# RMS-norm statistics moved from per-chunk PE accumulation to a GpSimd fp32 accumulator, with the scratch layout, PSUM bank rotation, pool-mixer staging and replica DMAs rearranged to match

A Trainium2 kernel in raw Bass for eight cores, reviewed for correctness before it was run.

## The reference

~~~python
import jax, jax.numpy as jnp
from jax import lax
import numpy as np
D_MODEL = 2048
BATCH = 4
SEQ = 2048
DEPTH = 2
DEC_BATCH = 128
DEC_SEQ = 1
PAST_LEN = 16384
PAGE_SIZE = 128
HEAD_DIM = 128
POOL_WIDTH = D_MODEL // 4
POOL_WINDOWS = (2, 4, 8, 16)
POOL_GW = POOL_WIDTH // len(POOL_WINDOWS)
POOL_BUF = max(POOL_WINDOWS) - 1
CONV_WIDTH = (D_MODEL - POOL_WIDTH) // 2
CONF_K = 31
SC_WIDTH = D_MODEL - POOL_WIDTH - CONV_WIDTH
SC_K = 3
FFN_K = 3
D_FF = ((8 * D_MODEL // 3 + 255) // 256) * 256
PLE_DIM = 256
IN_COLS = POOL_WIDTH + 2 * CONV_WIDTH + 3 * SC_WIDTH
EPS = 1e-6
kernel_name = "hybrid_pool_conformer_shortconv_decoder_step"
def rmsnorm(x, g):
    xf = x.astype(jnp.float32)
    y = xf * lax.rsqrt(jnp.mean(xf * xf, axis=-1, keepdims=True) + EPS)
    return (y * g.astype(jnp.float32)).astype(x.dtype)
def layernorm(x, g, b):
    xf = x.astype(jnp.float32)
    mu = jnp.mean(xf, axis=-1, keepdims=True)
    var = jnp.mean(jnp.square(xf - mu), axis=-1, keepdims=True)
    y = (xf - mu) * lax.rsqrt(var + EPS) * g.astype(jnp.float32) + b.astype(jnp.float32)
    return y.astype(x.dtype)
def causal_dwconv(buf, x, w):
    k = w.shape[0]
    xp = jnp.concatenate([buf.astype(x.dtype), x], axis=1)
    y = lax.conv_general_dilated(
        xp, w.astype(x.dtype)[:, None, :], window_strides=(1,), padding='VALID',
        dimension_numbers=('NWC', 'WIO', 'NWC'), feature_group_count=x.shape[-1])
    return y, xp[:, -(k - 1):]
def pool_mixer(u, buf, start, w_pool, scale):
    b, s, c = u.shape
    cat = jnp.concatenate([buf.astype(u.dtype), u], axis=1)
    cs = jnp.cumsum(cat.astype(jnp.float32), axis=1)
    cs = jnp.concatenate([jnp.zeros((b, 1, c), jnp.float32), cs], axis=1)
    pos = start + jnp.arange(s, dtype=jnp.int32)
    means = []
    for g, w in enumerate(POOL_WINDOWS):
        sl = slice(g * POOL_GW, (g + 1) * POOL_GW)
        wsum = cs[:, POOL_BUF + 1:, sl] - cs[:, POOL_BUF + 1 - w:POOL_BUF + 1 - w + s, sl]
        cnt = jnp.minimum(w, pos + 1).astype(jnp.float32)[None, :, None]
        means.append(wsum / cnt)
    d = (jnp.concatenate(means, axis=-1) - u.astype(jnp.float32)).astype(u.dtype)
    d = d.reshape(b, s, len(POOL_WINDOWS), POOL_GW)
    y = jnp.einsum('bsgc,gcd->bsgd', d, w_pool).reshape(b, s, c) * scale
    return y, cat[:, -POOL_BUF:]
def trunk_layer(h, p_i, st_pool, st_conf, st_sc, st_ffn, start,
                norm_mix, w_in, w_pool, pool_scale, conf_dw, conf_dw_b, conf_ln_g, conf_ln_b,
                conf_pw, conf_pw_b, sc_conv, w_out, norm_ffn, w_up, ffn_conv, w_down,
                norm_ple, ple_gate, ple_proj):
    hn = rmsnorm(h, norm_mix)
    z = hn @ w_in
    o = 0
    u_a = z[..., o:o + POOL_WIDTH]; o += POOL_WIDTH
    glu_a = z[..., o:o + CONV_WIDTH]; o += CONV_WIDTH
    glu_b = z[..., o:o + CONV_WIDTH]; o += CONV_WIDTH
    sc_b = z[..., o:o + SC_WIDTH]; o += SC_WIDTH
    sc_c = z[..., o:o + SC_WIDTH]; o += SC_WIDTH
    sc_h = z[..., o:o + SC_WIDTH]
    y_a, new_pool = pool_mixer(u_a, st_pool, start, w_pool, pool_scale)
    g = glu_a * jax.nn.sigmoid(glu_b)
    cb, new_conf = causal_dwconv(st_conf, g, conf_dw)
    cb = layernorm(cb + conf_dw_b, conf_ln_g, conf_ln_b)
    y_b = jax.nn.silu(cb) @ conf_pw + conf_pw_b
    v = sc_c * sc_h
    cv, new_sc = causal_dwconv(st_sc, v, sc_conv)
    y_c = sc_b * cv
    h = h + jnp.concatenate([y_a, y_b, y_c], axis=-1) @ w_out
    hn = rmsnorm(h, norm_ffn)
    up = hn @ w_up
    upc, new_ffn = causal_dwconv(st_ffn, up, ffn_conv)
    h = h + (jax.nn.silu(upc[..., :D_FF]) * upc[..., D_FF:]) @ w_down
    gate = jax.nn.sigmoid(rmsnorm(h, norm_ple) @ ple_gate)
    h = h + (p_i @ ple_proj) * gate
    return h, new_pool, new_conf, new_sc, new_ffn
def setup_inputs(seed: int = 0) -> dict:
    key = jax.random.key(seed)
    ks = jax.random.split(key, 32)
    f = jnp.float32
    nrm = lambda k, shape, s: jax.random.normal(k, shape, f) * s
    return {
        "x_prompt": nrm(ks[0], (BATCH, SEQ, D_MODEL), 1.0),
        "x_sample": nrm(ks[1], (DEC_BATCH, DEC_SEQ, D_MODEL), 1.0),
        "p_prompt": nrm(ks[2], (DEPTH, BATCH, SEQ, PLE_DIM), 1.0),
        "p_sample": nrm(ks[3], (DEPTH, DEC_BATCH, DEC_SEQ, PLE_DIM), 1.0),
        "state_pool": nrm(ks[4], (DEPTH, DEC_BATCH, POOL_BUF, POOL_WIDTH), 1.0),
        "state_conf": nrm(ks[5], (DEPTH, DEC_BATCH, CONF_K - 1, CONV_WIDTH), 0.5),
        "state_sc": nrm(ks[6], (DEPTH, DEC_BATCH, SC_K - 1, SC_WIDTH), 0.5),
        "state_ffn": nrm(ks[7], (DEPTH, DEC_BATCH, FFN_K - 1, 2 * D_FF), 1.0),
        "norm_mix": 1.0 + nrm(ks[8], (DEPTH, D_MODEL), 0.02),
        "w_in": nrm(ks[9], (DEPTH, D_MODEL, IN_COLS), D_MODEL ** -0.5),
        "w_pool": nrm(ks[10], (DEPTH, len(POOL_WINDOWS), POOL_GW, POOL_GW), POOL_GW ** -0.5),
        "pool_scale": 1.0 + nrm(ks[11], (DEPTH, POOL_WIDTH), 0.02),
        "conf_dw": nrm(ks[12], (DEPTH, CONF_K, CONV_WIDTH), CONF_K ** -0.5),
        "conf_dw_b": nrm(ks[13], (DEPTH, CONV_WIDTH), 0.02),
        "conf_ln_g": 1.0 + nrm(ks[14], (DEPTH, CONV_WIDTH), 0.02),
        "conf_ln_b": nrm(ks[15], (DEPTH, CONV_WIDTH), 0.02),
        "conf_pw": nrm(ks[16], (DEPTH, CONV_WIDTH, CONV_WIDTH), CONV_WIDTH ** -0.5),
        "conf_pw_b": nrm(ks[17], (DEPTH, CONV_WIDTH), 0.02),
        "sc_conv": nrm(ks[18], (DEPTH, SC_K, SC_WIDTH), SC_K ** -0.5),
        "w_out": nrm(ks[19], (DEPTH, D_MODEL, D_MODEL), D_MODEL ** -0.5),
        "norm_ffn": 1.0 + nrm(ks[20], (DEPTH, D_MODEL), 0.02),
        "w_up": nrm(ks[21], (DEPTH, D_MODEL, 2 * D_FF), D_MODEL ** -0.5),
        "ffn_conv": nrm(ks[22], (DEPTH, FFN_K, 2 * D_FF), FFN_K ** -0.5),
        "w_down": nrm(ks[23], (DEPTH, D_FF, D_MODEL), D_FF ** -0.5),
        "norm_ple": 1.0 + nrm(ks[24], (DEPTH, D_MODEL), 0.02),
        "ple_gate": nrm(ks[25], (DEPTH, D_MODEL, D_MODEL), D_MODEL ** -0.5),
        "ple_proj": nrm(ks[26], (DEPTH, PLE_DIM, D_MODEL), PLE_DIM ** -0.5),
        "norm_final": 1.0 + nrm(ks[27], (D_MODEL,), 0.02),
    }
def reference(x_prompt, x_sample, p_prompt, p_sample, state_pool, state_conf, state_sc, state_ffn,
              norm_mix, w_in, w_pool, pool_scale, conf_dw, conf_dw_b, conf_ln_g, conf_ln_b,
              conf_pw, conf_pw_b, sc_conv, w_out, norm_ffn, w_up, ffn_conv, w_down,
              norm_ple, ple_gate, ple_proj, norm_final):
    dt = x_prompt.dtype
    b = x_prompt.shape[0]
    z_pool = jnp.zeros((b, POOL_BUF, POOL_WIDTH), dt)
    z_conf = jnp.zeros((b, CONF_K - 1, CONV_WIDTH), dt)
    z_sc = jnp.zeros((b, SC_K - 1, SC_WIDTH), dt)
    z_ffn = jnp.zeros((b, FFN_K - 1, 2 * D_FF), dt)
    hp, hs = x_prompt, x_sample
    pp_l, ps_l, cp_l, cs_l, sp_l, ss_l, fp_l, fs_l = [], [], [], [], [], [], [], []
    for i in range(DEPTH):
        w = (norm_mix[i], w_in[i], w_pool[i], pool_scale[i], conf_dw[i], conf_dw_b[i],
             conf_ln_g[i], conf_ln_b[i], conf_pw[i], conf_pw_b[i], sc_conv[i], w_out[i],
             norm_ffn[i], w_up[i], ffn_conv[i], w_down[i], norm_ple[i], ple_gate[i], ple_proj[i])
        hp, a1, a2, a3, a4 = trunk_layer(hp, p_prompt[i], z_pool, z_conf, z_sc, z_ffn, 0, *w)
        hs, b1, b2, b3, b4 = trunk_layer(hs, p_sample[i], state_pool[i], state_conf[i],
                                         state_sc[i], state_ffn[i], PAST_LEN, *w)
        pp_l.append(a1); cp_l.append(a2); sp_l.append(a3); fp_l.append(a4)
        ps_l.append(b1); cs_l.append(b2); ss_l.append(b3); fs_l.append(b4)
    y_prompt = rmsnorm(hp, norm_final)
    y_sample = rmsnorm(hs, norm_final)
    return (y_prompt, y_sample,
            jnp.stack(pp_l), jnp.stack(ps_l),
            jnp.stack(cp_l), jnp.stack(cs_l),
            jnp.stack(sp_l), jnp.stack(ss_l),
            jnp.stack(fp_l), jnp.stack(fs_l))
~~~

## The kernel before

This version passed the check below.

Parts that the change does not touch are left out, as marked.

~~~python
import numpy as np
from contextlib import ExitStack
import concourse.bass as bass
import concourse.mybir as mybir
from concourse.bass_utils import run_bass_kernel_spmd
F32 = mybir.dt.float32
BF16 = mybir.dt.bfloat16
AF = mybir.ActivationFunctionType
ALU = mybir.AluOpType
AX = mybir.AxisListType
L = 2
D = 2048
KC = 16
DFF = 5632
FC = 44
NS = 16
TOK = 1024
HALO = 64
PE_ = HALO + TOK
W = PE_ + NS
NCORE = 8
EPS = 1e-6
POOLW = (2, 4, 8, 16)
NWB = 6
CUT1, CUT2 = 376, 740
WB = 376
FGS = (7, 7, 7, 7, 8, 8)
NSQ = 6
TAIL = 4
SIL_W = 3312
SQ_O = 3152
ACC_O = 4280
SQZ_O = 5920
WPL_O = 8144
ENGS = ("pe", "act", "dve", "pool", "sp")
class Buf:
    def __init__(self, name, sem=None):
        self.name = name
        self.sem = sem
        self.w = None
        self.r = {}
class _Rec:
    def __init__(self):
        self.calls = []
    def __getattr__(self, name):
# ... lines 46 to 48 left out
        return f
def _record(fn):
    r = _Rec()
    fn(r)
    return r.calls
class Sched:
# ... lines 55 to 66 left out
    def _waits(self, eng, deps):
        need = {}
        for d in deps:
            if d is None:
                continue
            s, v = d
            if v <= 0 or self.waited[eng].get(s, 0) >= v or (eng == "pe" and s == "pe"):
                continue
            need[s] = max(need.get(s, 0), v)
# ... lines 76 to 78 left out
    def _mark(self, tok, reads, writes):
        for b in reads:
            b.r[tok[0]] = max(b.r.get(tok[0], 0), tok[1])
        for b in writes:
            b.w = tok
            b.r = {}
    def op(self, eng, fn, reads=(), writes=(), extra=()):
        waits = self._waits(eng, self._deps(reads, writes, extra))
        self.cnt[eng] += 1
        self.q[eng].append((_record(fn), waits, (eng, 1)))
        tok = (eng, self.cnt[eng])
        self._mark(tok, reads, writes)
        return tok
    def dma(self, eng, fns, sem, reads=(), writes=(), extra=()):
        waits = self._waits(eng, self._deps(reads, writes, extra))
        for fn in (fns if isinstance(fns, list) else [fns]):
            self.cnt[sem] = self.cnt.get(sem, 0) + 16
            self.q[eng].append((_record(fn), waits, (sem, 16)))
            waits = []
        tok = (sem, self.cnt[sem])
        self._mark(tok, reads, writes)
        return tok
    def wait(self, eng, deps):
        waits = self._waits(eng, deps)
        if waits:
            self.q[eng].append((None, waits, None))
    def emit(self, eng, e, sems):
        for fn, waits, inc in self.q[eng]:
            for s, v in waits:
                e.wait_ge(sems[s], v)
# ... lines 109 to 114 left out
class Region:
    def __init__(self):
        self.live = []
    def new(self, name, lo, hi, sem=None):
        b = Buf(name, sem)
        keep = []
# ... lines 121 to 140 left out
COFF, NCST = _pack_consts()
OFF_P, OFF_C, OFF_S, NNS = 0, 4 * 31, 4 * 31 + 6 * 46, 4 * 31 + 6 * 46 + 6 * 18
def build_nc():
    nc = bass.Bass("TRN2", target_bir_lowering=False)
    dt_in = lambda n, s: nc.dram_tensor(n, s, F32, kind="ExternalInput").ap()
    dt_out = lambda n, s: nc.dram_tensor(n, s, F32, kind="ExternalOutput").ap()
# ... lines 147 to 168 left out
    with ExitStack() as es:
        sb = lambda n, shp, dt=F32: es.enter_context(nc.sbuf_tensor(n, shp, dt))
        h_t = sb("h", [128, KC, W])
        xa_t = sb("xa", [128, KC, W], BF16)
        xb_t = sb("xb", [128, KC, W], BF16)
        wb_t = sb("wb", [128, NWB, 2048], BF16)
        cst_t = sb("cstt", [128, NCST])
        rstd_t = sb("rstd", [128, W])
        ones_t = sb("ones", [128, 128], BF16)
        ns_t = sb("ns", [128, NNS])
        NU = 8400
        U_t = sb("U", [128, NU])
        ps_t = es.enter_context(nc.psum_tensor("ps", [128, 8, 512], F32))
        dma_sems = ["s_cst", "s_rep", "s_hist0", "s_hist1", "s_hp0", "s_hp1", "s_hs", "s_hf", "s_fo0", "s_fo1", "s_ns", "s_old", "s_wpl", "s_ptb", "s_ptw", "s_y"]
        dma_sems += [f"s_hx{i}" for i in range(12)] + [f"s_w{i}" for i in range(NWB)]
        sems = {n: es.enter_context(nc.semaphore(n)) for n in list(ENGS) + dma_sems}
        block = es.enter_context(nc.Block())
        class WRing:
            def __init__(self):
                self.jobs = []
                self.dry = True
            def reset(self, S):
                self.S = S
                self.cur = 0
                self.rec = 0
                self.free = NWB
                self.bufs = [Buf(f"w{i}", f"s_w{i}") for i in range(NWB)]
            def _fill(self):
                while self.rec < min(self.free, len(self.jobs)):
# ... lines 198 to 220 left out
        def program(S):
            ring.reset(S)
            RA, RB, RU = Region(), Region(), Region()
            cstB, onesB, nsB = Buf("cst"), Buf("ones"), Buf("ns")
            psB = [Buf(f"ps{i}") for i in range(8)]
            hB = [[Buf(f"h{k}_{b}") for b in range(3)] for k in range(KC)]
            rsB = [Buf(f"rstd{b}") for b in range(3)]
            st = {"pj": 0, "banks": list(range(8)), "full": False, "tick": 0}
            pend = []
            bg = []
            def cs(name, i0, n=1):
                o = COFF[name] + i0
                return cst_t[:, o:o + n]
            def at(name, o, n, dt=F32):
                m = n if dt is F32 else (n + 1) // 2
                assert o + m <= NU, (name, o + m)
                a = U_t[:, o:o + m]
                if dt is not F32:
                    a = a.bitcast(dt)[:, 0:n]
                return a, RU.new(name, o, o + m)
            def many(name, o, n, cnt, dt=F32):
                m = n if dt is F32 else (n + 1) // 2
                return [at(f"{name}{i}", o + i * m, n, dt) for i in range(cnt)]
            def bank():
                b = st["banks"][st["pj"] % len(st["banks"])]
                st["pj"] += 1
                return b
            def set_banks(bs):
                if st["banks"] != bs:
                    st["banks"] = bs
                    st["pj"] = 0
            def xchunk(reg, name, k, lo, hi):
                return reg.new(name, 2 * (k * W + lo), 2 * (k * W + hi))
            class Blocks:
                def __init__(self, s):
                    self.b = (s, CUT1, CUT2, W)
                def __call__(self, b):
                    return self.b[b], self.b[b + 1]
            def mm(slot, n, nk, lhs, rhs, rd, k0=0, first=True, last=True):
                def fn(e):
                    for k in range(nk):
                        e.matmul(ps_t[:, slot, 0:n], lhsT=lhs(k), rhs=rhs(k), start=(first and k == 0), stop=(last and k == nk - 1))
                S.op("pe", fn, reads=rd, writes=[psB[slot]])
            def proj(wv, rhs_t, lo, hi, rd_w, rd_x, fresh=False):
                slot = bank()
                step = 2 if fresh else KC
                for k0 in range(0, KC, step):
                    mm(slot, hi - lo, step, (lambda k, k0=k0: wv[:, k0 + k, :]), (lambda k, k0=k0: rhs_t[:, k0 + k, lo:hi]),
                       [rd_w] + [b for kk in range(k0, k0 + step) for b in rd_x[kk]], first=(k0 == 0), last=(k0 + step == KC))
                return slot
            def drain(n):
                while bg and n > 0:
                    bg.pop(0)[1]()
                    n -= 1
            def flush(tag):
                while any(t == tag for t, _ in bg):
                    bg.pop(0)[1]()
            def tick():
                st["tick"] += 1
                while pend and pend[0][0] <= st["tick"] - 2:
                    pend.pop(0)[1]()
                if st["full"] and not pend:
                    st["full"] = False
                    set_banks(list(range(8)))
            class Stats:
                def __init__(self, blk, after, o):
                    self.blk = blk
                    self.sq = many("sq", o, WB, NSQ, BF16)
                    self.n = 0
                    self.after = after
                    set_banks([0, 1, 2, 3, 4])
                def add(self, m, b):
                    lo, hi = self.blk(b)
                    n = hi - lo
                    sq, sqb = self.sq[self.n % NSQ]
                    self.n += 1
                    S.op("act", (lambda e: e.activation(out=sq[:, 0:n], in_=h_t[:, m, lo:hi], func=AF.Square)), reads=[hB[m][b]], writes=[sqb])
                    def go():
                        mm(5 + b, n, 1, (lambda k: ones_t[:]), (lambda k: sq[:, 0:n]), [onesB, sqb], first=(m == 0), last=(m == KC - 1))
                        if m == KC - 1:
                            rstd_from(5 + b, b, lo, hi)
                            self.after(b)
                    pend.append((st["tick"], go))
            def rstd_from(slot, b, lo, hi):
                S.op("act", (lambda e: e.activation(out=rstd_t[:, lo:hi], in_=ps_t[:, slot, 0:hi - lo], func=AF.Ln, scale=1.0 / D, bias=EPS)),
                     reads=[psB[slot]], writes=[rsB[b]])
                S.op("act", (lambda e: e.activation(out=rstd_t[:, lo:hi], in_=rstd_t[:, lo:hi], func=AF.Exp, scale=-0.5)), writes=[rsB[b]])
            def xscaled(eng, xt, xb, m, b, lo, hi, g):
                if eng == "act":
                    S.op("act", (lambda e: e.activation(out=xt[:, m, lo:hi], in_=h_t[:, m, lo:hi], func=AF.Identity, scale=g)), reads=[hB[m][b], cstB], writes=[xb])
                else:
                    S.op("dve", (lambda e: e.tensor_scalar(out=xt[:, m, lo:hi], in0=h_t[:, m, lo:hi], scalar1=g, scalar2=None, op0=ALU.mult)),
                         reads=[hB[m][b], cstB], writes=[xb])
            S.dma("sp", lambda e: e.dma_start(out=cst_t[:], in_=cst_in), "s_cst", writes=[cstB])
            S.op("dve", lambda e: e.memset(ones_t[:], 1.0), writes=[onesB])
            b0 = Blocks(0)
            for b in range(3):
                lo, hi = b0(b)
                for q in range(4):
                    S.dma("sp", (lambda e, q=q, lo=lo, hi=hi: e.dma_start(out=h_t[:, 4 * q:4 * q + 4, lo:hi], in_=xT[:, 4 * q:4 * q + 4, lo:hi])),
                          f"s_hx{4 * b + q}", writes=[hB[k][b] for k in range(4 * q, 4 * q + 4)])
            xinB = [[None] * 3 for _ in range(KC)]
            stats0 = Stats(b0, (lambda b: None), SQZ_O)
            def first_norm(b):
                lo, hi = b0(b)
                for k in range(KC):
                    stats0.add(k, b)
                    xinB[k][b] = xchunk(RA, f"x{k}{b}", k, lo, hi)
                    xscaled("dve", xa_t, xinB[k][b], k, b, lo, hi, cs("nmix", k))
                    if k >= 2:
                        pend.pop(0)[1]()
                while pend:
                    pend.pop(0)[1]()
            for l in range(L):
                z0 = 32 * l
                c0 = z0 + 30
                zb, ub, cb, fb = Blocks(z0), Blocks(z0 + 15), Blocks(c0), Blocks(z0 + 32)
                X_t, XR, C_t, CR = (xa_t, RA, xb_t, RB) if l == 0 else (xb_t, RB, xa_t, RA)
                fresh = [True] * 3
                def xjob(wbuf, wv, lo, hi, b, halo=False):
                    rd = [[xinB[k][b]] + ([xinB[k][b - 1]] if halo and b > 0 else []) for k in range(KC)]
                    f, fresh[b] = fresh[b], False
                    s_ = proj(wv, X_t, lo, hi, wbuf, rd, f)
                    tick()
                    return s_
                R0 = SIL_W
                sil_v = U_t[:, 0:SIL_W].bitcast(BF16).rearrange("p (j w) -> p j w", j=6)
                wpl_u, wplB = at("wpl", WPL_O, 512, BF16)
                wpl_v = wpl_u.rearrange("p (g d) -> p g d", g=4)
                S.dma("pool", (lambda e, l=l: e.dma_start(out=wpl_v, in_=w_pool[l * 512:(l + 1) * 512, :].rearrange("(g c) d -> c g d", c=128))),
                      "s_wpl", writes=[wplB])
                tb = many("tb", R0, WB, 2)
                ta = many("ta", R0 + 2 * WB, WB, 2)
                Gb = many("Gb", R0 + 4 * WB, W, 2, BF16)
                late = {}
                def late_new():
                    o_ = R0 + 4 * WB + W
                    late["d4"] = at("d4", o_, 1024, BF16)
                    late["hst"] = many("hst", o_ + 512, 480, 2)
                    late["tmpc"] = at("tmpc", o_ + 1472, 480)
                    late["r1"] = at("r1", o_ + 1952, 16)
                rep_v = C_t[:, 0:4, :]
                repB = CR.new("rep", 0, 8 * W)
                CB_v = C_t[:, 4:16, :].rearrange("p k w -> p (k w)").bitcast(F32).rearrange("p (j w) -> p j w", j=6)
                CBB = [[CR.new(f"CB{j}{b}", 8 * W + 4 * (j * W + cb(b)[0]), 8 * W + 4 * (j * W + cb(b)[1])) for b in range(3)] for j in range(6)]
                S.op("dve", (lambda e: e.memset(rep_v[:, :, z0:z0 + 4], 0.0)), writes=[repB])
                catB = [[None] * 3 for _ in range(KC)]
                def cat(k, b):
                    if catB[k][b] is None:
                        catB[k][b] = xchunk(CR, f"cat{k}{b}", k, *cb(b))
                    return catB[k][b]
                def conf_hist(j):
                    t, tB = late["hst"][j % 2]
                    S.dma("sp", (lambda e: e.dma_start(out=t, in_=hc_in[l, :, j, :])), f"s_hist{j % 2}", writes=[tB])
                def conf_dgen(j):
                    dv, dB = late["d4"]
                    wbc = cs("cd4", (l * 6 + j) * 32, 32).unsqueeze(2).broadcast_to([128, 32, 32])
                    idb = cs("id4", 0, 32).unsqueeze(1).broadcast_to([128, 32, 32])
                    S.op("dve", (lambda e: e.tensor_tensor(out=dv.rearrange("p (q m) -> p q m", q=32), in0=idb, in1=wbc, op=ALU.mult)), reads=[cstB], writes=[dB])
                def conf_pair(j):
                    wa, va = ring.take(w_in, l * 34 + 4 + j, 1, 0, KC)
                    wb, vb = ring.take(w_in, l * 34 + 10 + j, 1, 0, KC)
                    G, GB = Gb[j % 2]
                    for b in range(3):
# ... lines 385 to 396 left out
                        if b == 0 and j > 0:
                            conf_dgen(j - 1)
                        if b == 2 and j > 0:
                            conf_conv(j - 1)
                        S.op("dve", (lambda e: e.tensor_tensor(out=G[:, lo:hi], in0=tav[:, 0:n], in1=tbv[:, 0:n], op=ALU.mult)),
                             reads=[taB, tbB], writes=[GB])
                        if b == 2:
                            o = PE_ - 30 - lo
                            S.op("dve", (lambda e: e.tensor_tensor(out=ns_t[:, OFF_C + 46 * j:OFF_C + 46 * j + 46], in0=tav[:, o:o + 46], in1=tbv[:, o:o + 46], op=ALU.mult)),
                                 reads=[taB, tbB], writes=[nsB])
                    ring.done(2)
                    fns = []
                    for s in range(4):
                        for cg in range(4):
                            fns.append(lambda e, s=s, cg=cg: e.dma_start(out=rep_v[32 * s:32 * s + 32, cg, z0 + s:PE_], in_=G[32 * cg:32 * cg + 32, z0:PE_ - s]))
                    S.dma("sp", fns, "s_rep", reads=[GB], writes=[repB])
                def conf_sample(j):
                    (tv, tB), (pv, pB), (rv, rB) = late["hst"][j % 2], late["tmpc"], late["r1"]
                    wo = (l * 6 + j) * 31
                    p3 = pv.rearrange("p (b s) -> p b s", b=16)
                    S.op("dve", (lambda e: e.tensor_tensor(out=p3, in0=tv.rearrange("p (s b) -> p b s", b=16),
                                                           in1=cs("cdh", wo, 30).unsqueeze(1).broadcast_to([128, 16, 30]), op=ALU.mult)),
                         reads=[tB, cstB], writes=[pB])
                    S.op("dve", (lambda e: e.tensor_reduce(out=rv, in_=p3, axis=AX.X, op=ALU.add)), reads=[pB], writes=[rB])
                    S.op("dve", (lambda e: e.scalar_tensor_tensor(out=rv, in0=ns_t[:, OFF_C + 46 * j + 30:OFF_C + 46 * j + 46], scalar=cs("cdh", wo + 30), in1=rv,
                                                                  op0=ALU.mult, op1=ALU.add)), reads=[nsB, cstB], writes=[rB])
                    S.op("dve", (lambda e: e.tensor_scalar(out=CB_v[:, j, PE_:W], in0=rv, scalar1=cs("cdb", l * 6 + j), scalar2=None, op0=ALU.add)),
                         reads=[rB, cstB], writes=[CBB[j][2]])
                    if j + 2 < 6:
                        conf_hist(j + 2)
                def conf_conv(j):
                    dv, dB = late["d4"]
                    dv4 = dv.rearrange("p (r c m) -> p r c m", r=8, c=4)
                    bias = cs("cdb", l * 6 + j)
                    for b in range(3):
                        lo, hi = cb(b)
                        hp = min(hi, PE_)
                        slot = bank()
                        def fn(e):
                            for r in range(8):
                                for cg in range(4):
                                    e.matmul(ps_t[32 * cg:32 * cg + 32, slot, 0:hp - lo], lhsT=dv4[:, r, cg, :], rhs=rep_v[:, cg, lo - 4 * r:hp - 4 * r],
                                             start=(r == 0), stop=(r == 7))
                        S.op("pe", fn, reads=[dB, repB], writes=[psB[slot]])
                        S.op("act", (lambda e: e.activation(out=CB_v[:, j, lo:hp], in_=ps_t[:, slot, 0:hp - lo], func=AF.Identity, bias=bias)),
                             reads=[psB[slot], cstB], writes=[CBB[j][b]])
                        if b == 2:
                            conf_sample(j)
                        S.op("dve", (lambda e: e.tensor_copy(out=sil_v[:, j, lo:hi], in_=CB_v[:, j, lo:hi])), reads=[CBB[j][b]], writes=[silB[j][b]])
                JO = (3, 4, 5, 0, 1, 2)
                def ln_sum(b):
                    lo, hi = cb(b)
                    slot = bank()
                    mm(slot, hi - lo, 6, (lambda k: ones_t[:]), (lambda k: sil_v[:, k, lo:hi]), [onesB] + [silB[k][b] for k in range(6)])
                    return slot, lo, hi, hi - lo
                def ln_mean():
# ... lines 453 to 484 left out
                def pool_proj(g):
                    wbuf, wv = ring.take(w_in, l * 34 + g, 1, 0, KC)
                    for b in range(3):
                        lo, hi = ub(b)
                        s_ = xjob(wbuf, wv[:, 0], lo, hi, b)
                        S.op("dve", (lambda e: e.tensor_tensor(out=U_v[:, lo:hi], in0=ps_t[:, s_, 0:hi - lo], in1=rstd_t[:, lo:hi], op=ALU.mult)),
                             reads=[psB[s_], rsB[b]], writes=[UB])
                    ring.done()
                def pool_sums(g):
# ... lines 494 to 496 left out
                    for i in range(g + 1):
                        dst, dstB = psm[i % 2]
                        sh = 1 << i
                        lo = z0 + 15 + 2 * sh - 1
                        S.op("dve", (lambda e: e.tensor_tensor(out=dst[:, lo - 14:PE_ - 14], in0=src[:, lo - so:PE_ - so], in1=src[:, lo - sh - so:PE_ - sh - so], op=ALU.add)),
                             reads=[srcB], writes=[dstB])
                        src, srcB, so = dst, dstB, 14
                    dv, dB = pd[g % 2]
                    (tv, tB), (hv, hvB) = pt, ph[g % 2]
                    S.op("dve", (lambda e: e.scalar_tensor_tensor(out=dv[:, 0:PE_ - c0], in0=src[:, c0 - so:PE_ - so], scalar=1.0 / w, in1=U_v[:, c0:PE_], op0=ALU.mult, op1=ALU.subtract)),
                         reads=[srcB, UB], writes=[dB])
                    S.op("dve", (lambda e: e.tensor_tensor(out=tv, in0=src[:, HALO - so:HALO - so + 16], in1=cs("invc", 16 * g, 16), op=ALU.mult)), reads=[srcB, cstB], writes=[tB])
                    S.op("dve", (lambda e: e.tensor_tensor(out=dv[:, HALO - c0:HALO - c0 + 16], in0=tv, in1=U_v[:, HALO:HALO + 16], op=ALU.subtract)), reads=[tB, UB], writes=[dB])
                    S.op("dve", (lambda e: e.tensor_reduce(out=tv, in_=hv.rearrange("p (s b) -> p s b", b=16)[:, 16 - w:15, :].rearrange("p s b -> p b s"), axis=AX.X, op=ALU.add)),
                         reads=[hvB], writes=[tB])
                    S.op("dve", (lambda e: e.tensor_tensor(out=tv, in0=tv, in1=U_v[:, PE_:W], op=ALU.add)), reads=[UB], writes=[tB])
                    S.op("dve", (lambda e: e.scalar_tensor_tensor(out=dv[:, PE_ - c0:W - c0], in0=tv, scalar=1.0 / w, in1=U_v[:, PE_:W], op0=ALU.mult, op1=ALU.subtract)),
                         reads=[tB, UB], writes=[dB])
                def pool_hist(g):
                    t, tB = ph[g % 2]
                    S.dma("sp", (lambda e: e.dma_start(out=t, in_=hp_in[l, :, g, :])), f"s_hp{g % 2}", writes=[tB])
                def pool_mm(g):
                    dv, dB = pd[g % 2]
                    for b in range(3):
                        lo, hi = cb(b)
                        slot = bank()
                        mm(slot, hi - lo, 1, (lambda k: wpl_v[:, g, :]), (lambda k: dv[:, lo - c0:hi - c0]), [wplB, dB])
                        S.op("act", (lambda e: e.activation(out=C_t[:, g, lo:hi], in_=ps_t[:, slot, 0:hi - lo], func=AF.Identity, scale=cs("pscale", l * 4 + g))),
                             reads=[psB[slot], cstB], writes=[cat(g, b)])
                def sc_triple(j):
                    wc, vc = ring.take(w_in, l * 34 + 22 + j, 1, 0, KC)
# ... lines 528 to 530 left out
                    for b in range(3):
                        lo, hi = cb(b)
                        n = hi - lo
                        npr = min(hi, PE_) - lo
# ... lines 535 to 543 left out
                        S.op("dve", (lambda e: e.tensor_tensor(out=hv[:, 0:n], in0=ps_t[:, sg_, 0:n], in1=rstd_t[:, lo:hi], op=ALU.mult)),
                             reads=[psB[sg_], rsB[b]], writes=[hvB])
                        for k in (1, 0):
                            S.op("dve", (lambda e: e.scalar_tensor_tensor(out=cv[:, 0:npr], in0=V[:, k:k + npr], scalar=cs("scw", wo + k), in1=cv[:, 0:npr],
                                                                          op0=ALU.mult, op1=ALU.add)), reads=[VB, cstB], writes=[cvB])
                        if b == 2:
                            S.op("dve", (lambda e: e.tensor_copy(out=ns_t[:, OFF_S + 18 * j:OFF_S + 18 * j + 18], in_=V[:, npr:npr + 18])), reads=[VB], writes=[nsB])
                            S.op("dve", (lambda e: e.tensor_tensor(out=cv[:, npr:n], in0=cv[:, npr:n], in1=shc[0][:, 16 * j:16 * j + 16], op=ALU.add)), reads=[shc[1]], writes=[cvB])
                        S.op("dve", (lambda e: e.tensor_tensor(out=C_t[:, 10 + j, lo:hi], in0=hv[:, 0:n], in1=cv[:, 0:n], op=ALU.mult)), reads=[hvB, cvB], writes=[cat(10 + j, b)])
                    ring.done(3)
                silB = []
                for j in range(6):
                    conf_pair(j)
                    if j == 0:
                        st["full"] = True
                        tick()
                        silB += [[RU.new(f"sil{j_}{b}", (j_ * W + cb(b)[0]) // 2, (j_ * W + cb(b)[1]) // 2) for b in range(3)] for j_ in range(6)]
                        late_new()
                        conf_hist(0)
                        conf_hist(1)
                U_v, UB = at("U", R0, W)
                pool_proj(3)
                conf_dgen(5)
                conf_conv(5)
                psm = many("psm", R0 + W, W - 30, 2)
                o_ = R0 + W + 2 * (W - 30)
                pt = at("pt", o_, 16)
                ph = many("ph", o_ + 16, 240, 2)
                pd = many("pd", o_ + 496, W - 30, 2, BF16)
                pool_hist(3)
                pool_hist(2)
                pool_sums(3)
                pool_hist(1)
                pool_proj(2)
                ln_mean()
                pool_sums(2)
                pool_hist(0)
                pool_mm(3)
                pool_proj(1)
                pool_sums(1)
                pool_mm(2)
                pool_proj(0)
                pool_sums(0)
                pool_mm(1)
                rs2_v, rs2B = at("rs2", R0, W)
                o_ = R0 + W
                shb = many("shb", o_, WB + 2, 2)
                sV = many("sV", o_ + 2 * WB + 4, WB + 2, 2)
                scv = many("scv", o_ + 4 * WB + 8, WB, 2)
                shs = at("shs", o_ + 6 * WB + 8, 192)
                shc = at("shc", o_ + 6 * WB + 200, 96)
                assert o_ + 6 * WB + 296 <= R0 + W + 2 * (W - 30) + 496
                S.dma("sp", (lambda e: e.dma_start(out=shs[0].rearrange("p (j c) -> p j c", j=6), in_=hs_in[l])), "s_hs", writes=[shs[1]])
                ln_var()
                S.op("dve", (lambda e: e.tensor_tensor(out=rs2_v[:, z0:W], in0=rstd_t[:, z0:W], in1=rstd_t[:, z0:W], op=ALU.mult)), reads=rsB, writes=[rs2B])
                s4 = shs[0].rearrange("p (j k b) -> p j k b", j=6, k=2)
                S.op("dve", (lambda e: e.tensor_tensor(out=s4, in0=s4, in1=cs("scw", l * 18, 18).rearrange("p (j k) -> p j k", j=6)[:, :, 0:2].unsqueeze(3).broadcast_to([128, 6, 2, 16]), op=ALU.mult)),
                     reads=[cstB], writes=[shs[1]])
                S.op("dve", (lambda e: e.tensor_tensor(out=shc[0].rearrange("p (j b) -> p j b", j=6), in0=s4[:, :, 0, :], in1=s4[:, :, 1, :], op=ALU.add)), reads=[shs[1]], writes=[shc[1]])
                sc_triple(0)
                pool_mm(0)
                conf_out()
                for j in range(1, 6):
                    sc_triple(j)
                S.dma("sp", (lambda e: e.dma_start(out=ns_out[l], in_=ns_t[:])), "s_ns", reads=[nsB])
                ptw_u, ptwB = at("ptw", 0, 2 * D, BF16)
                ptb_u, ptbB = at("ptb", D, 2 * W, BF16)
                ptw_v = ptw_u.rearrange("p (k m) -> p k m", k=2)
                ptb_v = ptb_u.rearrange("p (k w) -> p k w", k=2)
                cats = catB
                def ffn_norm(b):
                    lo, hi = cb(b)
                    for k in range(KC):
                        def go(k=k):
                            xinB[k][b] = xchunk(XR, f"n{k}{b}", k, lo, hi)
                            S.op("dve", (lambda e: e.scalar_tensor_tensor(out=X_t[:, k, lo:hi], in0=h_t[:, k, lo:hi], scalar=cs("nffn", l * 16 + k), in1=rstd_t[:, lo:hi],
                                                                          op0=ALU.mult, op1=ALU.mult)), reads=[hB[k][b], rsB[b], cstB], writes=[xinB[k][b]])
                        bg.append((b, go))
                stats = Stats(cb, ffn_norm, SQ_O)
                for ms in [[m] for m in range(KC - TAIL)] + [list(range(KC - TAIL, KC))]:
                    ws = [ring.take(w_out, l * KC + m, 1, 0, KC) for m in ms]
                    for b in range(3):
                        lo, hi = cb(b)
                        for m, (wbuf, wv) in zip(ms, ws):
                            slot = proj(wv[:, 0], C_t, lo, hi, wbuf, [[cats[k][b]] for k in range(KC)])
                            tick()
                            S.op("dve", (lambda e: e.tensor_tensor(out=h_t[:, m, lo:hi], in0=ps_t[:, slot, 0:hi - lo], in1=h_t[:, m, lo:hi], op=ALU.add)),
                                 reads=[psB[slot]], writes=[hB[m][b]])
                            stats.add(m, b)
                            drain(4)
                            if b == 2:
                                ring.done()
                st["full"] = True
                S.dma("pool", (lambda e: e.dma_start(out=ptw_v, in_=ple_proj[l * 256:(l + 1) * 256, :].rearrange("(k p) m -> p k m", p=128))), "s_ptw", writes=[ptwB])
                S.dma("pool", (lambda e: e.dma_start(out=ptb_v[:, :, z0:W], in_=pT[l, :, :, z0:W])), "s_ptb", writes=[ptbB])
                S.dma("sp", [(lambda e: e.dma_start(out=op_out[l], in_=hp_in[l, :, :, 16:240])),
                             (lambda e: e.dma_start(out=oc_out[l], in_=hc_in[l, :, :, 16:480])),
                             (lambda e: e.dma_start(out=os_out[l], in_=hs_in[l, :, :, 16:32])),
                             (lambda e: e.dma_start(out=of_out[l], in_=hf_in[l, :, :, :, 16:32]))], "s_old")
                acc = many("acc", ACC_O, 2 * (WB - 12), 3)
                hin, hinB = at("hin", ACC_O + 6 * (WB - 12), 512)
                hcon = many("hcon", ACC_O + 6 * (WB - 12) + 512, 256, 2)
                fst = many("fst", ACC_O + 6 * (WB - 12) + 1024, 288, 2)
                actB = {}
                starts = [sum(FGS[:q]) for q in range(len(FGS))]
                cnum = {"n": 0}
                tail = []
# ... lines 651 to 716 left out
                def down(q, each):
                    j0, nj = starts[q], FGS[q]
                    for mp in range(KC // 2):
# ... lines 720 to 730 left out
                        ring.done()
                nq = len(FGS)
                for q in range(nq):
                    ffn_hist(q)
                    js = list(range(starts[q], starts[q] + FGS[q]))
                    if q == 0:
                        ffn_pairs(js[0:2], q)
                        js = js[2:]
                    for n_, j in enumerate(js):
                        ffn_pairs([j], q)
                        if 0 < q < nq - 1 and n_ == 1:
                            down(q - 1, lambda m, b: None)
                    ffn_saved(q)
                ffn_act()
                ffn_mul()
                down(nq - 2, lambda m, b: None)
                stats = Stats(fb, (lambda b: None), SQ_O)
                def last_down(m, b):
                    lo, hi = fb(b)
                    stats.add(m, b)
                    xinB[m][b] = xchunk(XR, f"p{m}{b}", m, lo, hi)
                    xscaled("dve" if (m + b) % 2 else "act", X_t, xinB[m][b], m, b, lo, hi, cs("nple", l * 16 + m))
                down(nq - 1, last_down)
                fresh = [True] * 3
                gs = many("gs", ACC_O, WB - 12, 2)
                pg = many("pg", ACC_O + 2 * (WB - 12), WB - 12, 2)
                xold = [list(r) for r in xinB]
                last = l == L - 1
                emb = {"n": 0, "prev": None, "stats": None}
                def final_norm(b):
                    lo, hi = fb(b)
                    for k in range(KC):
                        def go(k=k):
                            S.op("dve", (lambda e: e.scalar_tensor_tensor(out=h_t[:, k, lo:hi], in0=h_t[:, k, lo:hi], scalar=cs("nfin", k), in1=rstd_t[:, lo:hi],
                                                                          op0=ALU.mult, op1=ALU.mult)), reads=[rsB[b], cstB], writes=[hB[k][b]])
                            if k % 4 == 3:
                                S.dma("sp", (lambda e: e.dma_start(out=yT[:, k - 3:k + 1, lo - HALO:hi - HALO], in_=h_t[:, k - 3:k + 1, lo:hi])), "s_y",
                                      reads=[hB[i][b] for i in range(k - 3, k + 1)])
                        bg.append((b, go))
                def emb_rest():
# ... lines 771 to 814 left out
            drain(len(bg))
            S.wait("sp", [(s, S.cnt[s]) for s in ("s_y", "s_ns", "s_fo0", "s_fo1", "s_old")])
            assert ring.cur == len(ring.jobs)
        S0 = Sched()
        program(S0)
        ring.dry = False
        S = Sched()
# ... lines 822 to 846 left out
def prepare_inputs(inp):
# ... lines 848 to 881 left out
    put("id4", np.tile(np.eye(32, dtype=np.float32), (4, 1)))
# ... lines 883 to 916 left out
def assemble(results):
# ... lines 918 to 927 left out
    for c in range(NCORE):
# ... lines 929 to 931 left out
        Y = _unfm(np.asarray(r["yT"]))
# ... lines 933 to 958 left out
_NC = None
def kernel(**inputs):
    global _NC
    if _NC is None:
        _NC = build_nc()
# ... lines 964 to 967 left out
~~~

## The change

The change takes most of the sum-of-squares work off TensorE. ScalarE squares each chunk, GpSimd adds the squares into one fp32 accumulator per block, and a single fp32 ones-matmul plus one bf16 ones-matmul finish the cross-partition sum. The three PSUM banks reserved for statistics become free, so every projection rotates over all eight. The pool mixer's difference tiles move into their own output chunks of `C_t`, so the four pool matmuls can run together later. The replica DMAs are split over the SP and ACT queues, and the embedding weights load after the first FFN group.

~~~diff
--- before.py
+++ after.py
@@ -24,15 +24,16 @@
 NWB = 6
 CUT1, CUT2 = 376, 740
 WB = 376
 FGS = (7, 7, 7, 7, 8, 8)
-NSQ = 6
+NSQ = 3
 TAIL = 4
 SIL_W = 3312
-SQ_O = 3152
+SQP_O = 4608
+GS_O = 3152
 ACC_O = 4280
 SQZ_O = 5920
-WPL_O = 8144
+WPL_O = 7888
 ENGS = ("pe", "act", "dve", "pool", "sp")
 class Buf:
     def __init__(self, name, sem=None):
         self.name = name
@@ -174,13 +175,14 @@
         wb_t = sb("wb", [128, NWB, 2048], BF16)
         cst_t = sb("cstt", [128, NCST])
         rstd_t = sb("rstd", [128, W])
         ones_t = sb("ones", [128, 128], BF16)
+        onesf_t = sb("onesf", [128, 128])
         ns_t = sb("ns", [128, NNS])
-        NU = 8400
+        NU = 8272
         U_t = sb("U", [128, NU])
         ps_t = es.enter_context(nc.psum_tensor("ps", [128, 8, 512], F32))
-        dma_sems = ["s_cst", "s_rep", "s_hist0", "s_hist1", "s_hp0", "s_hp1", "s_hs", "s_hf", "s_fo0", "s_fo1", "s_ns", "s_old", "s_wpl", "s_ptb", "s_ptw", "s_y"]
+        dma_sems = ["s_cst", "s_rep0", "s_rep1", "s_hist0", "s_hist1", "s_hp0", "s_hp1", "s_hs", "s_hf", "s_fo0", "s_fo1", "s_ns", "s_old", "s_wpl", "s_ptb", "s_ptw", "s_y"]
         dma_sems += [f"s_hx{i}" for i in range(12)] + [f"s_w{i}" for i in range(NWB)]
         sems = {n: es.enter_context(nc.semaphore(n)) for n in list(ENGS) + dma_sems}
         block = es.enter_context(nc.Block())
         class WRing:
@@ -224,9 +226,9 @@
             cstB, onesB, nsB = Buf("cst"), Buf("ones"), Buf("ns")
             psB = [Buf(f"ps{i}") for i in range(8)]
             hB = [[Buf(f"h{k}_{b}") for b in range(3)] for k in range(KC)]
             rsB = [Buf(f"rstd{b}") for b in range(3)]
-            st = {"pj": 0, "banks": list(range(8)), "full": False, "tick": 0}
+            st = {"pj": 0, "tick": 0}
             pend = []
             bg = []
             def cs(name, i0, n=1):
                 o = COFF[name] + i0
@@ -241,15 +243,10 @@
             def many(name, o, n, cnt, dt=F32):
                 m = n if dt is F32 else (n + 1) // 2
                 return [at(f"{name}{i}", o + i * m, n, dt) for i in range(cnt)]
             def bank():
-                b = st["banks"][st["pj"] % len(st["banks"])]
                 st["pj"] += 1
-                return b
-            def set_banks(bs):
-                if st["banks"] != bs:
-                    st["banks"] = bs
-                    st["pj"] = 0
+                return (st["pj"] - 1) % 8
             def xchunk(reg, name, k, lo, hi):
                 return reg.new(name, 2 * (k * W + lo), 2 * (k * W + hi))
             class Blocks:
                 def __init__(self, s):
@@ -278,29 +275,34 @@
             def tick():
                 st["tick"] += 1
                 while pend and pend[0][0] <= st["tick"] - 2:
                     pend.pop(0)[1]()
-                if st["full"] and not pend:
-                    st["full"] = False
-                    set_banks(list(range(8)))
             class Stats:
                 def __init__(self, blk, after, o):
                     self.blk = blk
                     self.sq = many("sq", o, WB, NSQ, BF16)
+                    self.acc = many("sa", o + NSQ * WB // 2, WB, 3)
                     self.n = 0
                     self.after = after
-                    set_banks([0, 1, 2, 3, 4])
                 def add(self, m, b):
                     lo, hi = self.blk(b)
                     n = hi - lo
+                    sa, saB = self.acc[b]
+                    if m == 0:
+                        S.op("act", (lambda e: e.activation(out=sa[:, 0:n], in_=h_t[:, m, lo:hi], func=AF.Square)), reads=[hB[m][b]], writes=[saB])
+                        return
                     sq, sqb = self.sq[self.n % NSQ]
                     self.n += 1
                     S.op("act", (lambda e: e.activation(out=sq[:, 0:n], in_=h_t[:, m, lo:hi], func=AF.Square)), reads=[hB[m][b]], writes=[sqb])
+                    if m < KC - 1:
+                        S.op("pool", (lambda e: e.tensor_tensor(out=sa[:, 0:n], in0=sa[:, 0:n], in1=sq[:, 0:n], op=ALU.add)), reads=[sqb], writes=[saB])
+                        return
                     def go():
-                        mm(5 + b, n, 1, (lambda k: ones_t[:]), (lambda k: sq[:, 0:n]), [onesB, sqb], first=(m == 0), last=(m == KC - 1))
-                        if m == KC - 1:
-                            rstd_from(5 + b, b, lo, hi)
-                            self.after(b)
+                        slot = bank()
+                        S.op("pe", (lambda e: e.matmul(ps_t[:, slot, 0:n], lhsT=onesf_t[:], rhs=sa[:, 0:n], start=True, stop=False)), reads=[onesB, saB], writes=[psB[slot]])
+                        mm(slot, n, 1, (lambda k: ones_t[:]), (lambda k: sq[:, 0:n]), [onesB, sqb], first=False)
+                        rstd_from(slot, b, lo, hi)
+                        self.after(b)
                     pend.append((st["tick"], go))
             def rstd_from(slot, b, lo, hi):
                 S.op("act", (lambda e: e.activation(out=rstd_t[:, lo:hi], in_=ps_t[:, slot, 0:hi - lo], func=AF.Ln, scale=1.0 / D, bias=EPS)),
                      reads=[psB[slot]], writes=[rsB[b]])
@@ -312,8 +314,9 @@
                     S.op("dve", (lambda e: e.tensor_scalar(out=xt[:, m, lo:hi], in0=h_t[:, m, lo:hi], scalar1=g, scalar2=None, op0=ALU.mult)),
                          reads=[hB[m][b], cstB], writes=[xb])
             S.dma("sp", lambda e: e.dma_start(out=cst_t[:], in_=cst_in), "s_cst", writes=[cstB])
             S.op("dve", lambda e: e.memset(ones_t[:], 1.0), writes=[onesB])
+            S.op("dve", lambda e: e.memset(onesf_t[:], 1.0), writes=[onesB])
             b0 = Blocks(0)
             for b in range(3):
                 lo, hi = b0(b)
                 for q in range(4):
@@ -326,10 +329,8 @@
                 for k in range(KC):
                     stats0.add(k, b)
                     xinB[k][b] = xchunk(RA, f"x{k}{b}", k, lo, hi)
                     xscaled("dve", xa_t, xinB[k][b], k, b, lo, hi, cs("nmix", k))
-                    if k >= 2:
-                        pend.pop(0)[1]()
                 while pend:
                     pend.pop(0)[1]()
             for l in range(L):
                 z0 = 32 * l
@@ -359,12 +360,13 @@
                     late["hst"] = many("hst", o_ + 512, 480, 2)
                     late["tmpc"] = at("tmpc", o_ + 1472, 480)
                     late["r1"] = at("r1", o_ + 1952, 16)
                 rep_v = C_t[:, 0:4, :]
-                repB = CR.new("rep", 0, 8 * W)
+                repB = [CR.new("rep", 0, 8 * W), Buf("rep1")]
+                repB[1].r = dict(repB[0].r)
                 CB_v = C_t[:, 4:16, :].rearrange("p k w -> p (k w)").bitcast(F32).rearrange("p (j w) -> p j w", j=6)
                 CBB = [[CR.new(f"CB{j}{b}", 8 * W + 4 * (j * W + cb(b)[0]), 8 * W + 4 * (j * W + cb(b)[1])) for b in range(3)] for j in range(6)]
-                S.op("dve", (lambda e: e.memset(rep_v[:, :, z0:z0 + 4], 0.0)), writes=[repB])
+                S.op("dve", (lambda e: e.memset(rep_v[:, :, z0:z0 + 4], 0.0)), writes=repB)
                 catB = [[None] * 3 for _ in range(KC)]
                 def cat(k, b):
                     if catB[k][b] is None:
                         catB[k][b] = xchunk(CR, f"cat{k}{b}", k, *cb(b))
@@ -408,9 +410,10 @@
                     fns = []
                     for s in range(4):
                         for cg in range(4):
                             fns.append(lambda e, s=s, cg=cg: e.dma_start(out=rep_v[32 * s:32 * s + 32, cg, z0 + s:PE_], in_=G[32 * cg:32 * cg + 32, z0:PE_ - s]))
-                    S.dma("sp", fns, "s_rep", reads=[GB], writes=[repB])
+                    S.dma("sp", fns[0:8], "s_rep0", reads=[GB], writes=[repB[0]])
+                    S.dma("act", fns[8:16], "s_rep1", reads=[GB], writes=[repB[1]])
                 def conf_sample(j):
                     (tv, tB), (pv, pB), (rv, rB) = late["hst"][j % 2], late["tmpc"], late["r1"]
                     wo = (l * 6 + j) * 31
                     p3 = pv.rearrange("p (b s) -> p b s", b=16)
@@ -436,9 +439,9 @@
                             for r in range(8):
                                 for cg in range(4):
                                     e.matmul(ps_t[32 * cg:32 * cg + 32, slot, 0:hp - lo], lhsT=dv4[:, r, cg, :], rhs=rep_v[:, cg, lo - 4 * r:hp - 4 * r],
                                              start=(r == 0), stop=(r == 7))
-                        S.op("pe", fn, reads=[dB, repB], writes=[psB[slot]])
+                        S.op("pe", fn, reads=[dB] + repB, writes=[psB[slot]])
                         S.op("act", (lambda e: e.activation(out=CB_v[:, j, lo:hp], in_=ps_t[:, slot, 0:hp - lo], func=AF.Identity, bias=bias)),
                              reads=[psB[slot], cstB], writes=[CBB[j][b]])
                         if b == 2:
                             conf_sample(j)
@@ -500,9 +503,10 @@
                         lo = z0 + 15 + 2 * sh - 1
                         S.op("dve", (lambda e: e.tensor_tensor(out=dst[:, lo - 14:PE_ - 14], in0=src[:, lo - so:PE_ - so], in1=src[:, lo - sh - so:PE_ - sh - so], op=ALU.add)),
                              reads=[srcB], writes=[dstB])
                         src, srcB, so = dst, dstB, 14
-                    dv, dB = pd[g % 2]
+                    dv, dB = C_t[:, g, c0:W], xchunk(CR, f"d{g}", g, c0, W)
+                    pd[g] = (dv, dB)
                     (tv, tB), (hv, hvB) = pt, ph[g % 2]
                     S.op("dve", (lambda e: e.scalar_tensor_tensor(out=dv[:, 0:PE_ - c0], in0=src[:, c0 - so:PE_ - so], scalar=1.0 / w, in1=U_v[:, c0:PE_], op0=ALU.mult, op1=ALU.subtract)),
                          reads=[srcB, UB], writes=[dB])
                     S.op("dve", (lambda e: e.tensor_tensor(out=tv, in0=src[:, HALO - so:HALO - so + 16], in1=cs("invc", 16 * g, 16), op=ALU.mult)), reads=[srcB, cstB], writes=[tB])
@@ -515,9 +519,9 @@
                 def pool_hist(g):
                     t, tB = ph[g % 2]
                     S.dma("sp", (lambda e: e.dma_start(out=t, in_=hp_in[l, :, g, :])), f"s_hp{g % 2}", writes=[tB])
                 def pool_mm(g):
-                    dv, dB = pd[g % 2]
+                    dv, dB = pd[g]
                     for b in range(3):
                         lo, hi = cb(b)
                         slot = bank()
                         mm(slot, hi - lo, 1, (lambda k: wpl_v[:, g, :]), (lambda k: dv[:, lo - c0:hi - c0]), [wplB, dB])
@@ -554,10 +558,8 @@
                 silB = []
                 for j in range(6):
                     conf_pair(j)
                     if j == 0:
-                        st["full"] = True
-                        tick()
                         silB += [[RU.new(f"sil{j_}{b}", (j_ * W + cb(b)[0]) // 2, (j_ * W + cb(b)[1]) // 2) for b in range(3)] for j_ in range(6)]
                         late_new()
                         conf_hist(0)
                         conf_hist(1)
@@ -568,24 +570,21 @@
                 psm = many("psm", R0 + W, W - 30, 2)
                 o_ = R0 + W + 2 * (W - 30)
                 pt = at("pt", o_, 16)
                 ph = many("ph", o_ + 16, 240, 2)
-                pd = many("pd", o_ + 496, W - 30, 2, BF16)
+                pd = {}
                 pool_hist(3)
                 pool_hist(2)
                 pool_sums(3)
                 pool_hist(1)
                 pool_proj(2)
                 ln_mean()
                 pool_sums(2)
                 pool_hist(0)
-                pool_mm(3)
                 pool_proj(1)
                 pool_sums(1)
-                pool_mm(2)
                 pool_proj(0)
                 pool_sums(0)
-                pool_mm(1)
                 rs2_v, rs2B = at("rs2", R0, W)
                 o_ = R0 + W
                 shb = many("shb", o_, WB + 2, 2)
                 sV = many("sV", o_ + 2 * WB + 4, WB + 2, 2)
@@ -600,17 +599,14 @@
                 S.op("dve", (lambda e: e.tensor_tensor(out=s4, in0=s4, in1=cs("scw", l * 18, 18).rearrange("p (j k) -> p j k", j=6)[:, :, 0:2].unsqueeze(3).broadcast_to([128, 6, 2, 16]), op=ALU.mult)),
                      reads=[cstB], writes=[shs[1]])
                 S.op("dve", (lambda e: e.tensor_tensor(out=shc[0].rearrange("p (j b) -> p j b", j=6), in0=s4[:, :, 0, :], in1=s4[:, :, 1, :], op=ALU.add)), reads=[shs[1]], writes=[shc[1]])
                 sc_triple(0)
-                pool_mm(0)
+                for g in (3, 2, 1, 0):
+                    pool_mm(g)
                 conf_out()
                 for j in range(1, 6):
                     sc_triple(j)
                 S.dma("sp", (lambda e: e.dma_start(out=ns_out[l], in_=ns_t[:])), "s_ns", reads=[nsB])
-                ptw_u, ptwB = at("ptw", 0, 2 * D, BF16)
-                ptb_u, ptbB = at("ptb", D, 2 * W, BF16)
-                ptw_v = ptw_u.rearrange("p (k m) -> p k m", k=2)
-                ptb_v = ptb_u.rearrange("p (k w) -> p k w", k=2)
                 cats = catB
                 def ffn_norm(b):
                     lo, hi = cb(b)
                     for k in range(KC):
@@ -618,9 +614,9 @@
                             xinB[k][b] = xchunk(XR, f"n{k}{b}", k, lo, hi)
                             S.op("dve", (lambda e: e.scalar_tensor_tensor(out=X_t[:, k, lo:hi], in0=h_t[:, k, lo:hi], scalar=cs("nffn", l * 16 + k), in1=rstd_t[:, lo:hi],
                                                                           op0=ALU.mult, op1=ALU.mult)), reads=[hB[k][b], rsB[b], cstB], writes=[xinB[k][b]])
                         bg.append((b, go))
-                stats = Stats(cb, ffn_norm, SQ_O)
+                stats = Stats(cb, ffn_norm, 0)
                 for ms in [[m] for m in range(KC - TAIL)] + [list(range(KC - TAIL, KC))]:
                     ws = [ring.take(w_out, l * KC + m, 1, 0, KC) for m in ms]
                     for b in range(3):
                         lo, hi = cb(b)
@@ -632,11 +628,8 @@
                             stats.add(m, b)
                             drain(4)
                             if b == 2:
                                 ring.done()
-                st["full"] = True
-                S.dma("pool", (lambda e: e.dma_start(out=ptw_v, in_=ple_proj[l * 256:(l + 1) * 256, :].rearrange("(k p) m -> p k m", p=128))), "s_ptw", writes=[ptwB])
-                S.dma("pool", (lambda e: e.dma_start(out=ptb_v[:, :, z0:W], in_=pT[l, :, :, z0:W])), "s_ptb", writes=[ptbB])
                 S.dma("sp", [(lambda e: e.dma_start(out=op_out[l], in_=hp_in[l, :, :, 16:240])),
                              (lambda e: e.dma_start(out=oc_out[l], in_=hc_in[l, :, :, 16:480])),
                              (lambda e: e.dma_start(out=os_out[l], in_=hs_in[l, :, :, 16:32])),
                              (lambda e: e.dma_start(out=of_out[l], in_=hf_in[l, :, :, :, 16:32]))], "s_old")
@@ -740,21 +733,28 @@
                         ffn_pairs([j], q)
                         if 0 < q < nq - 1 and n_ == 1:
                             down(q - 1, lambda m, b: None)
                     ffn_saved(q)
+                    if q == 0:
+                        ptw_u, ptwB = at("ptw", 0, 2 * D, BF16)
+                        ptb_u, ptbB = at("ptb", D, 2 * W, BF16)
+                        ptw_v = ptw_u.rearrange("p (k m) -> p k m", k=2)
+                        ptb_v = ptb_u.rearrange("p (k w) -> p k w", k=2)
+                        S.dma("pool", (lambda e: e.dma_start(out=ptw_v, in_=ple_proj[l * 256:(l + 1) * 256, :].rearrange("(k p) m -> p k m", p=128))), "s_ptw", writes=[ptwB])
+                        S.dma("pool", (lambda e: e.dma_start(out=ptb_v[:, :, z0:W], in_=pT[l, :, :, z0:W])), "s_ptb", writes=[ptbB])
                 ffn_act()
                 ffn_mul()
                 down(nq - 2, lambda m, b: None)
-                stats = Stats(fb, (lambda b: None), SQ_O)
+                stats = Stats(fb, (lambda b: None), SQP_O)
                 def last_down(m, b):
                     lo, hi = fb(b)
                     stats.add(m, b)
                     xinB[m][b] = xchunk(XR, f"p{m}{b}", m, lo, hi)
                     xscaled("dve" if (m + b) % 2 else "act", X_t, xinB[m][b], m, b, lo, hi, cs("nple", l * 16 + m))
                 down(nq - 1, last_down)
                 fresh = [True] * 3
-                gs = many("gs", ACC_O, WB - 12, 2)
-                pg = many("pg", ACC_O + 2 * (WB - 12), WB - 12, 2)
+                gs = many("gs", GS_O, WB - 12, 2)
+                pg = many("pg", GS_O + 2 * (WB - 12), WB - 12, 2)
                 xold = [list(r) for r in xinB]
                 last = l == L - 1
                 emb = {"n": 0, "prev": None, "stats": None}
                 def final_norm(b):
~~~

## The check

The check is the build for the chip, then a run in the instruction-level simulator with its race detector on. The run must end, and the outputs must be finite and agree with the reference within bounds. The ways it can end:

A. it passes
B. a data race: two accesses to the same memory (SBUF, PSUM or DRAM) that nothing orders, a PSUM bank conflict among them
C. a semaphore race: a wait that different increments can meet, or an increment or clear that is not ordered with a wait and can change what the wait sees
D. deadlock or hang: instructions wait on each other for ever, whether the build finds the cycle, the simulator stops, or the run times out
E. NaN or inf turns up in an output or on the way
F. wrong values: finite, but they differ from the reference by more than the check allows
G. a read of memory that was never written or still holds another tile's data, or an access out of bounds
H. the build refuses the kernel: no space, an operand or instruction that the hardware rules do not allow, or a check of the builder such as low-precision accumulation
I. the chip stops the program with an error

## The review, before the run

**Statistics ring `sq`, NSQ = 3.** Only m = 15 still defers its read, in `go`, which runs two ticks later.
- In the `w_out` tail, add(15,b) uses slot n at tick T. The next iteration ticks to T+1 and uses n+1. The one after ticks to T+2, which records `go` before n+2 is taken.
- Slot n is rewritten only at n+3, and that write waits on `sqb.r["pe"]`.
- Two adds per tick would also hold where add(15,b) is the second add of its tick. In `first_norm`, `while pend` empties the list before the next block.

**Accumulator `sa`.** ACT writes it at m = 0 and GpSimd adds m = 1..14 with `reads=[sqb], writes=[saB]`. PE reads it with `[onesB, saB]`. `_waits` exempts only PE from waiting on itself, so the GpSimd read-modify-write chain is ordered by semaphore. Chunk 15 enters once, through the bf16 matmul.

**PSUM.** `go` takes one bank and issues the fp32 matmul with `start=True, stop=False`. It then issues `mm(..., first=False)` into the same bank, with nothing between them on PE. `psB[slot]` orders the old reader and the following Ln. Visible callers hold about three or four of the eight slots, so the extra rotation is safe.

**U layout in words.**
- One Stats takes 564 + 1128 = 1692.
- At SQZ_O it spans 5920–7612. `Gb` ends at 5920 and `wpl` is 7888–8144. `r1` ends exactly at 7888.
- At offset 0 it lies over `sil`, whose PE reads in `conf_out` are already recorded. `ptw` and `ptb` (0–3152) are now allocated after FFN group 0, when these statistics are finished.
- `gs`/`pg` are 3152–4608 and SQP is 4608–6300. `fst` ends at 8064, under NU = 8272.
- `onesf` costs 128 words and U shrinks by 128, so total space is unchanged.

**Overlap of SQP and SQZ (5920–6300).** This deserves the least trust, because the embedding code is not shown.
- The embedding statistics' `sq` may be allocated while the pre-embedding `go` for block 2 is pending on its `sa`.
- The first `sq` write is at m = 1, because m = 0 writes only its `sa`, which starts at 6484.
- That write needs `hB[1][0]`, hence a later PE projection, and `go` is recorded by the second projection's tick. PE order and the DVE semaphore therefore order it, even if the region snapshot missed the read.

**SQP over `acc`.** Stats is constructed after `ffn_act(); ffn_mul()`, so the last `acc` uses are recorded and inherited.

**`d{g}` in `C_t`.** It overwrites the replica area only after `conf_conv(5)`, and `CR.new` carries that PE read.
- In `pool_mm`, ACT writes `cat(g,b)` over the columns the matmul read. It waits on `psB[slot]`, so the matmul is complete.
- Blocks are disjoint, so later blocks' inputs survive. Columns c0..W are fully written: prompt part, first 16 real tokens, sample part.

**Replica DMAs.** Each queue adds 8×16 = 128 per pair, and waits use the full count.
- The convolution reads `[dB] + repB`, so it waits for both queues. The next pair's writes wait for that PE read, so no partial increments mix.
- `GB.r` holds both semaphores, which guards reuse of `G`.
- `repB[1]` is not in the region list, but the memset writes both buffers after the inherited waits. Later `C_t` users are ordered through PE, which waited on `s_rep1`.

**Deadlock.** Every wait names an earlier token in one program order. The ACT DMAs follow the previous convolution's evacuations in ACT's queue, and the GpSimd adds follow their squares.

**Legality and numerics.** The fp32 matmul has fp32 on both sides and at most 376 columns. GpSimd touches only SBUF, which the PSUM page of the Trainium skill requires. The ACT-queue copies are bf16 to bf16, so no cast is asked of a hardware-generated DMA. fp32 accumulation of squares is no worse than before.

**Residual doubt.** LayerNorm helpers using `C_t` chunks 0–3 as scratch would clobber `d{g}`. A hidden U allocation past 8272 would trip the assert in `at`. Nothing shown suggests either.

A 0.80, B 0.06, C 0.02, D 0.02, E 0.01, F 0.04, G 0.02, H 0.02, I 0.01

Forecast: A

## The result

The version passed the check. It also gave the right result on a Trainium2 chip.

## Which parts matter

Each of these was run through the same check:

- the change without its part at lines 316 to 412 (from `b0 = Blocks(0)`) of the kernel before: was refused by the build ("IndexError: pop from empty list /   line 818, in build_nc: program(S0) /   line 559, in program: conf_pair(j)")

## Why

The version passed the check and gave the right result on a chip. One run with a part left out is shown, and it decides one point. The rest is read from code.

**Deferred work in `first_norm`.** `add` now appends to `pend` only for m = 15. The old loop popped with `if k >= 2:` and `pend.pop(0)[1]()`. Without the part at lines 316 to 412, that pop stays while `pend` is still empty at k = 2, and the build reports "IndexError: pop from empty list". The unguarded pop could therefore not stay. That build stopped before it could say anything about the replica split in the same part.

**The square ring.** Three slots are enough because m = 0 takes none and m = 1..14 are read at once by the GpSimd add. In the `w_out` tail, `go` is recorded at the second following tick, before the slot three uses later is rewritten. That rewrite then waits for the PE read through `sqb`. A delay of four ticks instead of two would record the new square before the old read, so the matmul would sum the wrong chunk and give finite wrong values (not run).

**The accumulator.** `reads=[sqb], writes=[saB]` orders each GpSimd add after its square and after the previous add. The PE matmul reads `saB`, so it waits for the fourteenth add.

**The two closing matmuls.** They share one bank: first `start=True, stop=False`, then `mm(..., first=False)`. The Trainium skill's PSUM page says a starting matmul clears the bank's written bits. On a chip a second start would have left only chunk 15 in the sum (not run). `psB[slot]` orders the bank's earlier reader and the later `Ln`.

**Scratch in `U`.** One `Stats` takes 564 + 1128 = 1692 words.
- The `w_out` statistics now lie at 0–1692, under the later `ptw` at 0–2048. When the `w_out` loop ends, block 2's `go` has not been recorded. The loads were moved to `if q == 0:` after `ffn_saved(q)`, by which time it has. Left in place, the DMA would carry no dependency on that pending read (not run).
- The pre-embedding statistics lie at 4608–6300. `gs` and `pg` moved to 3152–4608. Left at `ACC_O`, they would span 4280–5736, across the squares and across accumulators a pending `go` may still read (not run).
- `r1` ends at 7888, where `wpl` begins, and `wpl` ends at 8144, below `NU = 8272`.

**Pool differences in `C_t`.** `d{g}` is created after `conf_conv(5)` is recorded, so the region carries that PE read. In `pool_mm` the ACT write covers exactly the columns its matmul read and waits on `psB[slot]`. Blocks do not overlap, so later inputs survive.

**Split replica DMAs.** Each queue adds 8 × 16 = 128 to its own semaphore, and the convolution reads `[dB] + repB`. The halves write partitions 0–63 and 64–127. `repB[1]` is outside the region list, but it copies the inherited readers, the memset writes both buffers, and later users of that memory are ordered through the PE read, which waited for both. Had the convolution read only `repB[0]`, the ACT-queue half would have raced it (not run).

**What is not settled.** No run isolates the ring size, the `U` offsets, the in-place pool tiles or the replica split. The embedding statistics, the LayerNorm helpers and `Region.new` are largely left out above, so their part in the argument is inferred from the pass.

## On a chip

In general a simulator pass leaves open the engines' real timing. For this version the chip run also gave the right result. Nothing shown says how many times it ran or whether it became faster.

## The review in hindsight

The forecast was right. The steps that decided it were counts: 564 + 1128 = 1692 words per `Stats`, region ends at 7612, 7888 and 8064, and slot n rewritten only at n+3, after `go` is recorded. It also saw that a read still sitting in `pend` is invisible to the region snapshot, and it worked that through for the overlap of the pre-embedding statistics with `SQZ_O`.

There is one real gap. The review says of `first_norm` only that "`while pend` empties the list before the next block". It never asks whether the removed line `if k >= 2:` had to go. Since `add` returns before `pend.append` for every m below 15, the old pop would have found an empty list at k = 2, and the run with that part left out fails with "pop from empty list". The gap did not affect the forecast.

The embedding code was named as the place of least trust. That was fair, because most of it is left out above. The pass does not by itself confirm the ordering argument given there.

## What to carry to other kernels

When a producer stops queuing deferred work on every trip, find every place that pops the queue; the run with that part left out failed at build on exactly such a pop. When deferred closures read scratch memory, count when each closure is recorded before placing a new tile over that memory, because a dependency tracker that works in recording order cannot see a read not yet recorded. When two matmuls finish one sum, check that only the first carries the start flag, since the Trainium skill's PSUM page says a second one loses the partial sum without an error.
